# A change to a kernel

A Trainium2 kernel in Tile for eight cores. Each change is traced through the code before it is run; then its result is given, and at the end why.

## The inputs

From the reference program:

~~~python
D_MODEL = 1024
BATCH = 1
SEQ = 512
DEPTH = 1
GRID_W = 64
D_CONV = 512
CONV_K = 31
NA_HEADS = 8
NA_HEAD_DIM = 64
D_NA = NA_HEADS * NA_HEAD_DIM
D_IN = 2 * D_CONV + 3 * D_NA
D_MIX = D_CONV + D_NA
WIN_H = 8
WIN_W = 16
QB = WIN_W
KBW = 2 * WIN_W
N_COL_BLOCKS = GRID_W // QB
N_EXPERTS = 32
TOP_K = 4
D_FF = D_MODEL
SWIGLU_LIMIT = 7.0
SWIGLU_ALPHA = 1.702
MOE_BLOCK = 128
EPS = 1e-5
kernel_name = "hybrid_conformer_conv_natten2d_moe_encoder"
_drawn_inputs = setup_float32
def setup_float32(seed: int = 0) -> dict:
    key = jax.random.key(0)
    ks = jax.random.split(key, 22)
    def nrm(k, shape, scale):
        return jax.random.normal(k, shape, jnp.float32) * scale
    return {
        "x": nrm(ks[0], (BATCH, SEQ, D_MODEL), 1.0),
        "g_mix": 1.0 + nrm(ks[1], (DEPTH, D_MODEL), 0.02),
        "w_in": nrm(ks[2], (DEPTH, D_MODEL, D_IN), D_MODEL ** -0.5),
        "b_in": nrm(ks[3], (DEPTH, D_IN), 0.01),
        "conv_w": nrm(ks[4], (DEPTH, CONV_K, D_CONV), CONV_K ** -0.5),
        "conv_b": nrm(ks[5], (DEPTH, D_CONV), 0.01),
        "ln_g": 1.0 + nrm(ks[6], (DEPTH, D_CONV), 0.02),
        "ln_b": nrm(ks[7], (DEPTH, D_CONV), 0.01),
        "rpb": nrm(ks[8], (DEPTH, NA_HEADS, 2 * WIN_H - 1, 2 * WIN_W - 1), 0.02),
        "w_out": nrm(ks[9], (DEPTH, D_MIX, D_MODEL), D_MIX ** -0.5),
        "b_out": nrm(ks[10], (DEPTH, D_MODEL), 0.01),
        "g_ffn": 1.0 + nrm(ks[11], (DEPTH, D_MODEL), 0.02),
        "w_router": nrm(ks[12], (DEPTH, D_MODEL, N_EXPERTS), D_MODEL ** -0.5),
        "b_router": nrm(ks[13], (DEPTH, N_EXPERTS), 0.01),
        "w_gate": nrm(ks[14], (DEPTH, N_EXPERTS, D_MODEL, D_FF), D_MODEL ** -0.5),
        "b_gate": nrm(ks[15], (DEPTH, N_EXPERTS, D_FF), 0.01),
        "w_up": nrm(ks[16], (DEPTH, N_EXPERTS, D_MODEL, D_FF), D_MODEL ** -0.5),
        "b_up": nrm(ks[17], (DEPTH, N_EXPERTS, D_FF), 0.01),
        "w_down": nrm(ks[18], (DEPTH, N_EXPERTS, D_FF, D_MODEL), D_FF ** -0.5),
        "b_down": nrm(ks[19], (DEPTH, N_EXPERTS, D_MODEL), 0.01),
        "g_final": 1.0 + nrm(ks[20], (D_MODEL,), 0.02),
    }
def setup_float32(seed=0):
    import zlib
    import numpy as np
    out = dict(_drawn_inputs(seed))
    spreads = {}
    factors = {'ln_b': 4.794,
     'rpb': 4.608,
     'b_gate': 8.0,
     'b_up': 8.0,
     'b_down': 8.0,
     'g_final': 8.702,
     'b_in': 2.667}
    for name, (base, spread) in spreads.items():
        noise = np.random.default_rng([zlib.crc32(name.encode()), seed]).standard_normal(out[name].shape)
        drawn = base * np.exp(spread * noise) if base else spread * noise
        out[name] = __import__('jax').numpy.asarray(drawn.astype(out[name].dtype))
    for name, factor in factors.items():
        out[name] = (out[name] * factor).astype(out[name].dtype)
    return out
def setup_inputs():
    return {k: jnp.asarray(v).astype(jnp.bfloat16) for k, v in setup_float32(0).items()}
~~~

## The kernel

This version passes the check below. Lines that stand in the diff are not repeated here, as marked.

~~~python
import numpy as np
import ml_dtypes
import concourse.bass as bass
from concourse import mybir
F32 = mybir.dt.float32
BF = mybir.dt.bfloat16
ACT = mybir.ActivationFunctionType
ALU = mybir.AluOpType
AX = mybir.AxisListType
GROUPS = [list(range(8))]
CORES = ("core_a", "core_b", "hbm")
EPS = 1e-5
START = (0, 8, 24, 32)
def input_shard_spec():
    return {
        "conv_w": (None, None, CORES),
        "conv_b": (None, CORES),
        "rpb": (None, CORES, None, None),
        "w_gate": (None, CORES, None, None),
        "b_gate": (None, CORES, None),
        "w_up": (None, CORES, None, None),
        "b_up": (None, CORES, None),
        "w_down": (None, CORES, None, None),
    }
def _consts():
    idn = np.eye(128, dtype=np.float32)
    anti = idn[::-1]
    tri = np.triu(np.ones((128, 128), np.float32), 1)
    ones = np.ones((128, 128), np.float32)
    iota = np.tile(np.arange(128, dtype=np.float32), (128, 1))
    id2 = np.concatenate([np.eye(64), np.eye(64)], 0).astype(np.float32)
    masks = np.zeros((3, 128, 32), np.float32)
    for m, (n, st) in enumerate(((0, 0), (1, 8), (3, 32))):
        for p in range(128):
            qc = 15 - (p % 16)
            col = 16 * n + qc
            c0 = min(max(col - 8, 0), 48)
            kc = st + np.arange(32)
            masks[m, p] = np.where((kc >= c0) & (kc < c0 + 16), 0.0, -1e30)
    mk = masks.transpose(1, 0, 2).reshape(128, 96)
    return np.concatenate([idn, anti, tri, ones, iota, id2, mk], 1).astype(ml_dtypes.bfloat16)
def kernel(tc, ins, outs):
    nc = tc.nc
    out = outs[0]
    cst_d = nc.inline_tensor(_consts(), name="cst_tab")
    padrow = 96
    pad_np = np.zeros((15, padrow), np.float32).astype(ml_dtypes.bfloat16)
    x = ins["x"]
    xf = x.rearrange("o t d -> (o t) d")
# ... lines 50 to 56 stand in the diff
        def ps(shape, dt=F32):
            return pp.tile(shape, dt, name="ps", tag="ps")
        nhalf = cp.tile([128, 4], F32, name="nhalf")
# ... lines 60 to 66 stand in the diff
        tri = cst[:, 256:384]
        ones = cst[:, 384:512]
        iota = cst[:, 512:640]
        id2 = cst[:, 640:704]
        maskr = cst[:, 704:800]
        junk = wk.tile([128, 1024], BF, name="junk")
        nc.sync.dma_start(out=x_sb[:, 0, :], in_=xf[0:128, :])
# ... lines 74 to 85 stand in the diff
        for hh in range(2):
            nc.scalar.dma_start(out=cwr[0:31, 64 * hh:64 * hh + 64], in_=ins["conv_w"].rearrange("o k c -> (o k) c"))
        vr = cp.tile([16, 128], BF, name="vr")
        nc.vector.memset(vr[:], 0.0)
        biv = ins["b_in"].rearrange("o (j e) -> (o j) e", j=5)
        nc.sync.dma_start(out=vr[8:13, 0:64], in_=biv[:, bass.ds(pid * 64, 64)])
        nc.sync.dma_start(out=vr[8:13, 64:128], in_=biv[:, bass.ds(pid * 64, 64)])
        nc.sync.dma_start(out=vr[13:14, 0:64], in_=ins["conv_b"][:, :])
        nc.sync.dma_start(out=vr[0:4, :], in_=ins["ln_g"].rearrange("o (a p) -> (o a) p", p=128))
        nc.sync.dma_start(out=vr[4:8, :], in_=ins["ln_b"].rearrange("o (a p) -> (o a) p", p=128))
        rpad = dp.tile([16, padrow], BF, name="rpad")
        rsb = cp.tile([16, padrow], BF, name="rsb")
        nc.gpsimd.memset(rsb[:], 0.0)
        nc.gpsimd.dma_start(out=rsb[0:15, 32:63], in_=ins["rpb"].rearrange("o h a b -> (o h a) b"))
        onef = cp.tile([128, 128], F32, name="onef")
        nc.gpsimd.memset(onef[:], 1.0)
        onem = cp.tile([64, 64], F32, name="onem")
# ... lines 103 to 109 stand in the diff
        toep = cp.tile([128, 8, padrow], BF, name="toep")
        rp = rpad[:]
        src = bass.AP(tensor=rp.tensor, offset=rp.offset, ap=[[padrow, 8], [1, 16], [1, 8 * padrow]])
        bout = cp.tile([1, 1024], BF, name="bout")
        w_rt = cp.tile([128, 8, 32], BF, name="w_rt")
        b_rt = cp.tile([64, 32], BF, name="b_rt")
        bgu = cp.tile([72, 128], BF, name="bgu")
        b_dn = cp.tile([32, 1024], BF, name="b_dn")
        gfin = cp.tile([64, 1024], BF, name="gfin")
        x_own = wk.tile([64, 1024], BF, name="x_own")
        nc.sync.dma_start(out=x_own[:], in_=xf[bass.ds(pid * 64, 64), :])
        small = [
            (toep[:], src),
            (bgu[64:72, :], ins["g_ffn"].rearrange("o (k p) -> (o k) p", p=128)),
            (w_rt[:], ins["w_router"].rearrange("o (k p) e -> p (o k) e", p=128)),
            (bout[:], ins["b_out"][:, :]),
            (b_rt[:], ins["b_router"].broadcast_to([64, 32])),
            (bgu[0:32, :], ins["b_gate"].rearrange("o e (k p) -> (o e k) p", p=128)),
            (bgu[32:64, :], ins["b_up"].rearrange("o e (k p) -> (o e k) p", p=128)),
# ... lines 129 to 154 stand in the diff
        for _ in range(24):
            nc.tensor.matmul(pw[:], lhsT=warm[:, 0:128], rhs=warm[:], start=True, stop=True)
        idf = cp.tile([128, 128], F32, name="idf")
        nc.vector.tensor_copy(out=idf[:], in_=idn)
        gmf = cp.tile([128, 8], F32, name="gmf")
# ... lines 160 to 166 stand in the diff
        for j in (0, 1, 2, 3):
            pt = ps([128, 8, 128], BF)
            for k in range(8):
                nc.tensor.transpose(pt[:, k, :], x_sb[:, j, k::8], idn)
            nc.scalar.copy(xT[:, 0:4, 128 * j:128 * j + 128], pt[:, 0:4, :])
# ... lines 172 to 184 stand in the diff
            nc.vector.scalar_tensor_tensor(out=wl[:, k, :], in0=w_in[:, k, 0:2].rearrange("p j c -> p (j c)"), scalar=gmf[:, k:k + 1],
                                           in1=wh[:, k, 0:2].rearrange("p j c -> p (j c)"), op0=ALU.mult, op1=ALU.subtract)
        diag = wk.tile([128, 4, 128], F32, name="diag", tag="b2", bufs=8)
        for j in range(4):
            nc.vector.tensor_scalar(out=diag[:, j, :], in0=idf[:], scalar1=rst[:, j:j + 1], scalar2=None, op0=ALU.mult)
        whv = wh[:].rearrange("p k j c -> p k (j c)")
# ... lines 191 to 199 stand in the diff
        colv = cp.tile([128, 16], F32, name="colv")
        nc.vector.tensor_copy(out=colv[:], in_=pcol[:, 0:16])
        nc.vector.tensor_scalar(out=colv[:, 0:8], in0=pcol[:, 0:8], scalar1=0.5, scalar2=None, op0=ALU.mult)
        nc.vector.tensor_scalar(out=colv[:, 9:10], in0=pcol[:, 9:10], scalar1=0.5, scalar2=None, op0=ALU.mult)
        nc.vector.tensor_scalar(out=colv[:, 10:11], in0=pcol[:, 10:11], scalar1=0.125, scalar2=None, op0=ALU.mult)
        for k in range(8):
            nc.tensor.matmul(pqk[:], lhsT=whv[:, k, 128:256], rhs=xT[:, k, :], start=k == 0, stop=k == 7)
        for k in range(8):
            nc.tensor.matmul(pvt[:], lhsT=whv[:, k, 256:320], rhs=xT[:, k, :], start=k == 0, stop=k == 7)
        ag = wk.tile([128, 512], F32, name="ag", tag="b2", bufs=8)
        nc.vector.tensor_tensor(out=ag[:], in0=pag[:], in1=rsb_[:], op=ALU.mult)
        th = wk.tile([64, 512], F32, name="th", tag="b2", bufs=8)
        nc.scalar.activation(out=th[:], in_=ag[64:128], func=ACT.Tanh, bias=colv[64:128, 9:10], scale=0.5)
        a_sb = wk.tile([64, 512], F32, name="a_sb", tag="b2", bufs=8)
        nc.scalar.activation(out=a_sb[:], in_=ag[0:64], func=ACT.Identity, bias=colv[0:64, 8:9])
        qk = wk.tile([128, 512], F32, name="qk", tag="b2", bufs=8)
        nc.vector.tensor_tensor(out=qk[:], in0=pqk[:], in1=rsb_[:], op=ALU.mult)
# ... lines 217 to 224 stand in the diff
        nc.vector.tensor_tensor(out=v32[:], in0=pvt[:], in1=rsb_[0:64], op=ALU.mult)
        vT = wk.tile([64, 4, 8, 32], BF, name="vT", tag="b2", bufs=8)
        pvv = v32[:].rearrange("p (r c) -> p r c", c=64)
        for n in range(4):
            if n % 2:
                nc.scalar.activation(out=vT[:, n], in_=pvv[:, :, START[n]:START[n] + 32], func=ACT.Identity, bias=colv[0:64, 12:13])
            else:
                nc.vector.tensor_scalar(out=vT[:, n], in0=pvv[:, :, START[n]:START[n] + 32], scalar1=colv[0:64, 12:13], scalar2=None, op0=ALU.add)
        bias = cp.tile([128, 3, 8, 32], BF, name="bias")
        for m in range(3):
            nc.gpsimd.tensor_tensor(out=bias[:, m], in0=toep[:, :, (32, 24, 16)[m]:(64, 56, 48)[m]],
                                    in1=maskr[:, 32 * m:32 * m + 32].unsqueeze(1).broadcast_to([128, 8, 32]), op=ALU.add)
        ms = wk.tile([128, 4, 64], BF, name="ms")
        negm = cp.tile([128, 4], F32, name="negm")
        rsum = cp.tile([128, 4], F32, name="rsum")
        rinv = cp.tile([128, 4], F32, name="rinv")
# ... lines 241 to 252 stand in the diff
            nc.tensor.matmul(psc[:], lhsT=qT[:, 128 * n:128 * n + 128], rhs=kv[:, :, START[n]:START[n] + 32], start=False, stop=True)
            nc.vector.tensor_reduce(out=negm[:, n:n + 1], in_=psc[:], axis=AX.XY, op=ALU.max, negate=True)
            nc.scalar.activation(out=p_sb[:, n, :], in_=psc[:].rearrange("p a b -> p (a b)"), func=ACT.Exp, bias=negm[:, n:n + 1], accum_out=rsum[:, n:n + 1])
            nc.vector.reciprocal(out=rinv[:, n:n + 1], in_=rsum[:, n:n + 1])
        def ptrans(n):
            pt = ps([128, 2, 128], BF)
# ... lines 259 to 301 stand in the diff
            nc.scalar.activation(out=sq[:], in_=dlt[:], func=ACT.Square)
            pvar = ps([64, 1])
            for r in range(4):
                nc.tensor.matmul(pvar[:], lhsT=sq[:, r, :], rhs=onb[:], start=r == 0, stop=r == 3)
            rv = cp.tile([64, 1], F32, name="rv")
            nc.vector.tensor_scalar(out=rv[:], in0=pvar[:], scalar1=EPS, scalar2=None, op0=ALU.add)
            rsqrt_col(rv[:])
            rdg = cp.tile([64, 64], F32, name="rdg")
            nc.vector.tensor_scalar(out=rdg[:], in0=idf[0:64, 0:64], scalar1=rv[:], scalar2=None, op0=ALU.mult)
# ... lines 311 to 339 stand in the diff
        nc.vector.tensor_copy(out=bgf[:].rearrange("p e k -> p (e k)"), in_=pbg[:, 0:32])
        buf1 = cp.tile([128, 4, 8], F32, name="buf1")
# ... lines 342 to 349 stand in the diff
        h_sb = wk.tile([64, 1024], F32, name="h_sb", tag="b4", bufs=3)
        hss = cp.tile([64, 2], F32, name="hss")
        for hh in range(2):
            nc.vector.tensor_copy(out=h_sb[:, 512 * hh:512 * hh + 512], in_=ph[hh][:])
            nc.scalar.activation(out=junk[0:64, 512 * hh:512 * hh + 512], in_=ph[hh][:], func=ACT.Square, accum_out=hss[:, hh:hh + 1])
        hr = cp.tile([64, 1], F32, name="hr")
        nc.vector.tensor_tensor(out=hr[:], in0=hss[:, 0:1], in1=hss[:, 1:2], op=ALU.add)
        nc.vector.tensor_scalar(out=hr[:], in0=hr[:], scalar1=1.0 / 1024, scalar2=EPS, op0=ALU.mult, op1=ALU.add)
# ... lines 358 to 364 stand in the diff
            inc_a = cc.remote_dma_broadcast_einops(xall[:], xn2[:], remote_sem=cc.sems[0], repeat="R (n q) c -> S (R q) n c", sizes={"q": 16})
            px = ps([128, 8, 64])
            for k in range(8):
                nc.tensor.transpose(px[:, k, :], h_sb[:, 128 * k:128 * k + 128], idf[0:64, 0:64])
            xr = wk.tile([128, 2, 8, 64], BF, name="xr", tag="b2", bufs=8)
            nc.scalar.copy(xr[:, 0], px[:])
            nc.vector.tensor_tensor(out=xr[:, 1], in0=px[:], in1=xr[:, 0], op=ALU.subtract)
            plg = ps([64, 32])
            for i, (a_, b_) in enumerate(((0, 0), (0, 1), (1, 0))):
                for k in range(8):
                    nc.tensor.matmul(plg[:], lhsT=xr[:, a_, k, :], rhs=wrh[:, b_, k, :], start=i == 0 and k == 0, stop=i == 2 and k == 7)
            lg = cp.tile([64, 32], F32, name="lg")
            nc.vector.scalar_tensor_tensor(out=lg[:], in0=plg[:], scalar=hr[:], in1=b_rt[:], op0=ALU.mult, op1=ALU.add)
            t8 = cp.tile([64, 8], F32, name="t8")
            nc.vector.max(out=t8[:], in_=lg[:])
            nm = cp.tile([64, 1], F32, name="nm")
            nc.vector.tensor_scalar(out=nm[:], in0=t8[:, 0:1], scalar1=-1.0, scalar2=None, op0=ALU.mult)
            ex = cp.tile([64, 32], F32, name="ex")
            nc.scalar.activation(out=ex[:], in_=lg[:], func=ACT.Exp, bias=nm[:])
            gs = cp.tile([64, 1], F32, name="gs")
            gt = cp.tile([64, 32], F32, name="gt")
            nc.vector.scalar_tensor_tensor(out=gt[:], in0=lg[:], scalar=t8[:, 3:4], in1=ex[:], op0=ALU.is_ge, op1=ALU.mult, accum_out=gs[:])
            nc.vector.reciprocal(out=gs[:], in_=gs[:])
            nc.vector.tensor_scalar(out=gt[:], in0=gt[:], scalar1=gs[:], scalar2=None, op0=ALU.mult)
            pgt = ps([32, 64])
            nc.tensor.transpose(pgt[:], gt[:], idf[0:64, 0:64])
            nc.vector.tensor_copy(out=gT[:], in_=pgt[:])
            inc_b = cc.remote_dma_broadcast_einops(ga[:], gT[:], remote_sem=cc.sems[1], rearrange="R (S e) (n q) -> S e n R q", sizes={"q": 16})
            gTb = cp.tile([32, 64], BF, name="gTb")
            nc.vector.tensor_copy(out=gTb[:], in_=pgt[:])
            cc.wait_inc(cc.sems[1], inc_b, acquire=[ga[:]])
            cc.wait_inc(cc.sems[0], inc_a, acquire=[xall[:]])
        pgn = ps([128, 4, 4])
        for n in range(4):
            nc.tensor.transpose(pgn[:, n, :], ga[:, n].rearrange("e r q -> e (r q)"), idf[0:4, 0:4])
        gtok = cp.tile([128, 4, 4], F32, name="gtok")
# ... lines 401 to 406 stand in the diff
        for n in range(4):
# ... lines 408 to 413 stand in the diff
        P = wk.tile([128, 4, 4, 128], BF, name="P", tag="b5", bufs=2)
# ... lines 415 to 429 stand in the diff
            for n in range(4):
                nc.tensor.matmul(pgs[:, e:e + 1], lhsT=P[:, n, e, :], rhs=gtokb[:, n, e:e + 1], start=n == 0, stop=n == 3)
        gsl = cp.tile([128, 4], F32, name="gsl")
        nc.vector.tensor_scalar(out=gsl[:], in0=pgs[:], scalar1=0.5, scalar2=None, op0=ALU.mult)
        for e in range(4):
            pt = ps([128, 4, 128], BF)
# ... lines 436 to 452 stand in the diff
                for f in range(4):
                    fi = 4 * b + f
                    nc.vector.tensor_scalar(out=g1[:, f, :], in0=pgt_[:, f, :], scalar1=bgf[:, e, fi:fi + 1], scalar2=7.0, op0=ALU.add, op1=ALU.min)
                nc.scalar.activation(out=t1[:], in_=g1[:], func=ACT.Tanh, scale=0.851)
                for f in range(4):
                    fi = 4 * b + f
                    nc.scalar.activation(out=u1[:, f, :], in_=put_[:, f, :], func=ACT.Identity, bias=buf1[:, e, fi:fi + 1])
# ... lines 460 to 474 stand in the diff
                for e in range(4):
                    nc.tensor.matmul(py[:], lhsT=PT[:, e, n, :], rhs=y_sb[:, e, 512 * hh:512 * hh + 512], start=e == 0, stop=e == 3)
                if hh:
                    nc.vector.tensor_copy(out=ysend[:, n, 512:1024], in_=py[:])
                else:
                    nc.scalar.copy(ysend[:, n, 0:512], py[:])
        yr = wk.tile([64, 1024], BF, name="yr", tag="b2", bufs=8)
        with tc.collective(replica_groups=GROUPS, shared_outs=[yr[:]], shared_ins=[ysend[:]], sems=1) as cc:
            inc = cc.remote_dma_broadcast_einops(yr[:], ysend[:], remote_sem=cc.sems[0], reduce="R (S q) n c -> S (n q) c", op=ALU.add, sizes={"q": 16})
            cc.wait_inc(cc.sems[0], inc, acquire=[yr[:]], acquire_for_writing=[ysend[:]])
        fss = cp.tile([64, 2], F32, name="fss")
        fr = cp.tile([64, 1], F32, name="fr")
        hf = wk.tile([64, 1024], F32, name="hf", tag="b4", bufs=3)
        for hh in range(2):
            sl = slice(512 * hh, 512 * hh + 512)
            pb = ps([64, 512])
            nc.tensor.matmul(pb[:], lhsT=gTb[:], rhs=b_dn[:, sl], start=True, stop=True)
            nc.vector.tensor_tensor(out=h_sb[:, sl], in0=h_sb[:, sl], in1=pb[:], op=ALU.add)
        for hh in range(2):
            sl = slice(512 * hh, 512 * hh + 512)
            nc.vector.tensor_tensor(out=hf[:, sl], in0=h_sb[:, sl], in1=yr[:, sl], op=ALU.add)
            nc.scalar.activation(out=junk[0:64, sl], in_=hf[:, sl], func=ACT.Square, accum_out=fss[:, hh:hh + 1])
        nc.vector.tensor_tensor(out=fr[:], in0=fss[:, 0:1], in1=fss[:, 1:2], op=ALU.add)
        nc.vector.tensor_scalar(out=fr[:], in0=fr[:], scalar1=1.0 / 1024, scalar2=EPS, op0=ALU.mult, op1=ALU.add)
# ... lines 499 to 505 stand in the diff
        ov = out.rearrange("o (r n q) d -> (o r) q n d", r=8, n=4)
        for r in range(8):
            eng = nc.sync if r % 2 == 0 else nc.scalar
            eng.dma_start(out=ov[r], in_=oall[16 * r:16 * r + 16])
~~~

## The check

Each version is built for the chip and then run in the instruction-level simulator with its race detector on. The run must end, and the outputs must be finite and agree with the reference within bounds. A version can fail by a data race, a semaphore race, a deadlock, NaN or inf, wrong values, a read of memory that it has not written, or a refusal by the build. The simulator fills memory that was never written with NaN and refuses most reads of bytes that still belong to an earlier tile. Tile gives a tile its slot at its first write; tiles of one tag take their slots in the order in which the code first writes them, while other ready work may be reordered; a deadlock over slots is found when the kernel is built.

## Change 1, to the kernel above

~~~diff
--- before.py
+++ after.py
@@ -50,7 +50,7 @@
     with (
         tc.sbuf_pool(name="cp", bufs=1) as cp,
         tc.sbuf_pool(name="wk", bufs=1) as wk,
-        tc.sbuf_pool(name="wp", bufs=13) as wp,
+        tc.sbuf_pool(name="wp", bufs=14) as wp,
         tc.psum_pool(name="pp", bufs=8) as pp,
         tc.tile_pool(name="dp", bufs=1, space=bass.MemoryType.DRAM) as dp,
     ):
@@ -60,7 +60,7 @@
         nc.gpsimd.memset(nhalf[:], -0.5)
         def rsqrt_col(ap):
             nc.gpsimd.tensor_tensor(out=ap, in0=ap, in1=nhalf[0:ap.shape[0], 0:ap.shape[1]], op=ALU.pow)
-        x_sb = wk.tile([128, 4, 1024], BF, name="x_sb", tag="b8", bufs=4)
+        x_sb = wk.tile([128, 4, 1024], BF, name="x_sb", tag="b8", bufs=3)
         cst = cp.tile([128, 128 * 5 + 64 + 96], BF, name="cst")
         idn = cst[:, 0:128]
         anti = cst[:, 128:256]
@@ -74,12 +74,14 @@
         nc.scalar.dma_start(out=cst[:, 0:128], in_=cst_d[:, 0:128])
         nc.scalar.dma_start(out=x_sb[:, 1, :], in_=xf[128:256, :])
         nc.scalar.activation(out=junk[0:1, 0:4], in_=nhalf[0:1, :], func=ACT.Tanh)
+        nc.sync.dma_start(out=x_sb[:, 3, :], in_=xf[384:512, :])
+        nc.scalar.dma_start(out=x_sb[:, 2, :], in_=xf[256:384, :])
         pid = nc.sync.partition_id()
         w_in = wk.tile([128, 8, 5, 64], BF, name="w_in", tag="b5", bufs=2)
-        nc.sync.dma_start(out=w_in[:].rearrange("p k j c -> p (k j) c"),
-                          in_=ins["w_in"].rearrange("o (p k) (j e) -> p (o k j) e", k=8, j=5)[:, :, bass.ds(pid * 64, 64)])
-        nc.scalar.dma_start(out=x_sb[:, 2, :], in_=xf[256:384, :])
-        nc.sync.dma_start(out=x_sb[:, 3, :], in_=xf[384:512, :])
+        w_inv = ins["w_in"].rearrange("o (p k) (j e) -> p (o k j) e", k=8, j=5)
+        for hh in range(2):
+            nc.sync.dma_start(out=w_in[:, 4 * hh:4 * hh + 4].rearrange("p k j c -> p (k j) c"),
+                              in_=w_inv[:, 20 * hh:20 * hh + 20, bass.ds(pid * 64, 64)])
         gmg = cp.tile([128, 8], BF, name="gmg")
         nc.scalar.dma_start(out=gmg[:], in_=ins["g_mix"].rearrange("o (p k) -> p (o k)", k=8))
         cwr = cp.tile([32, 128], BF, name="cwr")
@@ -103,7 +105,7 @@
         nc.gpsimd.memset(onem[:], 1.0 / 512)
         onb = cp.tile([128, 1], BF, name="onb")
         nc.gpsimd.memset(onb[:], 1.0 / 512)
-        U = wk.tile([128, 544], BF, name="U")
+        U = wk.tile([128, 544], BF, name="U", tag="b1", bufs=6)
         nc.gpsimd.memset(U[:], 0.0)
         nc.gpsimd.dma_start(out=rpad[:], in_=rsb[:])
         nc.sync.dma_start(out=cst[:, 128:800], in_=cst_d[:, 128:800])
@@ -129,26 +131,43 @@
             (b_dn[:], ins["b_down"].rearrange("o e d -> (o e) d")),
             (gfin[:], ins["g_final"].rearrange("(o d) -> o d", o=1).broadcast_to([64, 1024])),
         ]
-        stream = []
-        def load_half(nm, src_, hh):
+        SYNC = mybir.DependencyInfo(mybir.DependencyClass.Sync, mybir.DependencyReason.DATA)
+        pieces, stream = [], []
+        def queue_half(nm, src_, hh):
             t = wp.tile([128, 8, 512], BF, name=nm, tag="w")
             for q in range(4):
-                d = nc.sync.dma_start(out=t[:, 2 * q:2 * q + 2, :], in_=src_[:, 2 * q:2 * q + 2, 512 * hh:512 * hh + 512])
+                pieces.append((t[:, 2 * q:2 * q + 2, :], src_[:, 2 * q:2 * q + 2, 512 * hh:512 * hh + 512]))
+            return t
+        def pump(n, after=None):
+            for o_, i_ in pieces[:n]:
+                d = nc.sync.dma_start(out=o_, in_=i_)
                 if len(stream) >= 4:
-                    tc.add_manual_dep(d.ins, stream[-4].ins.name, mybir.DependencyInfo(mybir.DependencyClass.Sync, mybir.DependencyReason.DATA), reason="bound the pieces in flight")
+                    tc.add_manual_dep(d.ins, stream[-4].ins.name, SYNC, reason="bound the pieces in flight")
+                if after is not None:
+                    tc.add_manual_dep(d.ins, after.ins.name, SYNC, reason="leave the queues to the exchange")
+                    after = None
                 stream.append(d)
                 if small:
-                    o_, i_ = small.pop(0)
-                    nc.sync.dma_start(out=o_, in_=i_)
-            return t
+                    o2, i2 = small.pop(0)
+                    nc.sync.dma_start(out=o2, in_=i2)
+            del pieces[:n]
         wov = ins["w_out"].rearrange("o (k p) d -> p (o k) d", p=128)
-        w_out = [load_half("w_out", wov, hh) for hh in range(2)]
-        wts = []
-        for e in range(4):
-            vs = [ins[nm][0, e].rearrange("(k p) f -> p k f", p=128) for nm in ("w_gate", "w_up", "w_down")]
-            g0, u0, g1_, u1_ = (load_half(f"w{i}", vs[i % 2], i // 2) for i in range(4))
-            d0, d1 = (load_half(f"wd{i}", vs[2], i) for i in range(2))
-            wts.append(((g0, g1_), (u0, u1_), (d0, d1)))
+        w_out = [queue_half("w_out", wov, hh) for hh in range(2)]
+        wv_ = [[ins[nm][0, e].rearrange("(k p) f -> p k f", p=128) for nm in ("w_gate", "w_up", "w_down")] for e in range(4)]
+        wgu, wdn = [None] * 4, [None] * 4
+        def queue_gu(e):
+            wgu[e] = [[queue_half(f"w{i}", wv_[e][i], b) for i in range(2)] for b in range(2)]
+        def queue_d(e):
+            wdn[e] = [queue_half("wd", wv_[e][2], b) for b in range(2)]
+        queue_gu(0)
+        queue_gu(1)
+        queue_d(0)
+        queue_gu(2)
+        queue_d(1)
+        queue_gu(3)
+        queue_d(2)
+        queue_d(3)
+        pump(24)
         warm = cp.tile([128, 256], BF, name="warm")
         nc.vector.memset(warm[:], 0.0)
         pw = ps([128, 256])
@@ -160,7 +179,7 @@
         nc.vector.tensor_copy(out=gmf[:], in_=gmg[:])
         ssq = cp.tile([128, 4], F32, name="ssq")
         rst = cp.tile([128, 4], F32, name="rst")
-        xT = wk.tile([128, 8, 512], BF, name="xT", tag="b8", bufs=4)
+        xT = wk.tile([128, 8, 512], BF, name="xT", tag="b8", bufs=3)
         wh = wk.tile([128, 8, 5, 64], BF, name="wh", tag="b5", bufs=2)
         wl = wk.tile([128, 8, 128], BF, name="wl", tag="b2", bufs=8)
         pcol = ps([128, 64], BF)
@@ -172,13 +191,15 @@
             nc.vector.tensor_copy(out=xT[:, 4:8, 128 * j:128 * j + 128], in_=pt[:, 4:8, :])
             nc.scalar.activation(out=junk[:], in_=x_sb[:, j, :], func=ACT.Square, accum_out=ssq[:, j:j + 1])
         nc.tensor.transpose(pcol[:, 16:47], cwr[0:31, :], cst[0:31, 0:31])
-        cwh = cp.tile([128, 31], F32, name="cwh")
-        nc.vector.tensor_scalar(out=cwh[:], in0=pcol[:, 16:47], scalar1=0.5, scalar2=None, op0=ALU.mult)
+        cwh = cp.tile([128, 32], F32, name="cwh")
+        nc.vector.memset(cwh[:], 0.0)
+        nc.vector.tensor_scalar(out=cwh[:, 0:31], in0=pcol[:, 16:47], scalar1=0.5, scalar2=None, op0=ALU.mult)
         nc.gpsimd.tensor_scalar(out=rst[:], in0=ssq[:], scalar1=1.0 / 1024, scalar2=EPS, op0=ALU.mult, op1=ALU.add)
         rsqrt_col(rst[:])
-        dg = wk.tile([128, 31, 64], BF, name="dg", tag="b4", bufs=3)
-        nc.gpsimd.tensor_tensor(out=dg[:], in0=id2.unsqueeze(1).broadcast_to([128, 31, 64]),
-                                in1=cwh[:].unsqueeze(2).broadcast_to([128, 31, 64]), op=ALU.mult)
+        dg = wk.tile([128, 16, 2, 64], BF, name="dg", tag="b4", bufs=3)
+        for hh in range(2):
+            nc.gpsimd.tensor_tensor(out=dg[:, 8 * hh:8 * hh + 8], in0=id2.unsqueeze(1).unsqueeze(1).broadcast_to([128, 8, 2, 64]),
+                                    in1=cwh[:].rearrange("p (h j) -> p j h", h=2)[:, 8 * hh:8 * hh + 8].unsqueeze(3).broadcast_to([128, 8, 2, 64]), op=ALU.mult)
         for k in range(8):
             nc.vector.tensor_scalar(out=wh[:, k], in0=w_in[:, k], scalar1=gmf[:, k:k + 1], scalar2=None, op0=ALU.mult)
         for k in range(8):
@@ -191,9 +212,9 @@
         pag, pqk, pvt, prs = ps([128, 512]), ps([128, 512]), ps([64, 512]), ps([128, 512])
         for k in range(8):
             nc.tensor.matmul(pag[:], lhsT=whv[:, k, 0:128], rhs=xT[:, k, :], start=k == 0, stop=False)
+        nc.tensor.matmul(prs[:], lhsT=onef[:], rhs=diag[:].rearrange("p j t -> p (j t)"), start=True, stop=True)
         for k in range(8):
             nc.tensor.matmul(pag[:], lhsT=wl[:, k, :], rhs=xT[:, k, :], start=False, stop=k == 7)
-        nc.tensor.matmul(prs[:], lhsT=onef[:], rhs=diag[:].rearrange("p j t -> p (j t)"), start=True, stop=True)
         rsb_ = wk.tile([128, 512], F32, name="rs_b", tag="b2", bufs=8)
         nc.scalar.copy(rsb_[:], prs[:])
         nc.tensor.transpose(pcol[:, 0:16], vr[:], cst[0:16, 0:16])
@@ -217,8 +238,8 @@
         nc.vector.scalar_tensor_tensor(out=th[:], in0=th[:], scalar=1.0, in1=a_sb[:], op0=ALU.add, op1=ALU.mult)
         nc.scalar.copy(U[0:64, 15:527], th[:])
         nc.vector.tensor_tensor(out=U[64:128, 15:527], in0=th[:], in1=U[0:64, 15:527], op=ALU.subtract)
-        qT = wk.tile([64, 512], BF, name="qT")
-        kT = wk.tile([64, 512], BF, name="kT")
+        qT = wk.tile([64, 512], BF, name="qT", tag="b1", bufs=6)
+        kT = wk.tile([64, 512], BF, name="kT", tag="b1", bufs=6)
         nc.scalar.activation(out=qT[:].rearrange("p (n i q) -> p n i q", n=4, q=16), in_=qk[0:64, :].rearrange("p (i n q) -> p n i q", n=4, q=16), func=ACT.Identity, bias=colv[0:64, 10:11], scale=0.125)
         nc.vector.tensor_scalar(out=kT[:], in0=qk[64:128, :], scalar1=colv[64:128, 11:12], scalar2=None, op0=ALU.add)
         v32 = wk.tile([64, 512], F32, name="v32", tag="b2", bufs=8)
@@ -241,12 +262,14 @@
         kv = kT[:].rearrange("p (i c) -> p i c", c=64)
         p_sb = wk.tile([128, 4, 256], BF, name="p_sb", tag="b2", bufs=8)
         pT_sb = wk.tile([128, 4, 2, 128], BF, name="pT_sb", tag="b2", bufs=8)
-        v_sb = wk.tile([128, 8, 64], BF, name="v_sb")
+        v_sb = wk.tile([128, 8, 64], BF, name="v_sb", tag="b1", bufs=6)
         vTf = vT[:].rearrange("p n r c -> p (n r c)")
-        pcv = ps([64, 512])
+        pcv, pcx = ps([128, 512]), ps([128, 16])
         def conv_taps(lo, hi):
             for j in range(lo, hi):
-                nc.tensor.matmul(pcv[:], lhsT=dg[:, j, :], rhs=U[:, j:j + 512], start=j == 0, stop=j == 30)
+                w_ = dg[:, j].rearrange("p h c -> p (h c)")
+                nc.tensor.matmul(pcv[:], lhsT=w_, rhs=U[:, j:j + 512], start=j == 0, stop=j == 15)
+                nc.tensor.matmul(pcx[:], lhsT=w_, rhs=U[:, j + 512:j + 528], start=j == 0, stop=j == 15)
         def scores(n):
             psc = ps([128, 8, 32])
             nc.tensor.matmul(psc[:], lhsT=anti, rhs=bias[:, (0, 1, 1, 2)[n]], start=True, stop=False)
@@ -259,43 +282,58 @@
             for hh in range(2):
                 nc.tensor.transpose(pt[:, hh, :], p_sb[:, n, 128 * hh:128 * hh + 128], idn)
             nc.vector.tensor_copy(out=pT_sb[:, n], in_=pt[:])
-        scores(0)
-        scores(1)
+        for n in range(3):
+            scores(n)
         pv = ps([128, 8, 64], BF)
         for i in range(8):
             nc.tensor.transpose(pv[:, i, :], vTf[:, 128 * i:128 * i + 128], cst[0:64, 0:64])
         nc.vector.tensor_copy(out=v_sb[:], in_=pv[:])
-        conv_taps(0, 31)
-        scores(2)
+        conv_taps(0, 5)
         scores(3)
-        cT = wk.tile([64, 512], F32, name="cT", tag="b2", bufs=8)
-        nc.scalar.activation(out=cT[:], in_=pcv[:], func=ACT.Identity, bias=colv[0:64, 13:14])
+        for n in range(3):
+            ptrans(n)
+        conv_taps(5, 11)
+        ptrans(3)
         po = ps([128, 4, 64])
-        for n in range(4):
-            ptrans(n)
         for n in range(4):
             for hh in range(2):
                 nc.tensor.matmul(po[:, n, :], lhsT=pT_sb[:, n, hh, :], rhs=v_sb[:, 2 * n + hh, :], start=hh == 0, stop=hh == 1)
             nc.vector.tensor_scalar(out=ms[:, n, :], in0=po[:, n, :], scalar1=rinv[:, n:n + 1], scalar2=None, op0=ALU.mult)
+        conv_taps(11, 16)
+        clo = wk.tile([64, 512], F32, name="clo", tag="b2", bufs=8)
+        nc.scalar.copy(clo[:, 0:496], pcv[64:128, 16:512])
+        nc.vector.tensor_copy(out=clo[:, 496:512], in_=pcx[64:128, :])
+        cT = wk.tile([64, 512], F32, name="cT", tag="b2", bufs=8)
+        nc.vector.scalar_tensor_tensor(out=cT[:], in0=pcv[0:64, :], scalar=colv[0:64, 13:14], in1=clo[:], op0=ALU.add, op1=ALU.add)
         cr = wk.tile([64, 8, 64], F32, name="cr", tag="b2", bufs=8)
         mr = wk.tile([16, 8, 4, 64], BF, name="mr", tag="b4", bufs=3)
         ph = [ps([64, 512]), ps([64, 512])]
         for hh in range(2):
             nc.tensor.matmul(ph[hh][:], lhsT=cst[0:64, 0:64], rhs=x_own[:, 512 * hh:512 * hh + 512], start=True, stop=False)
             nc.tensor.matmul(ph[hh][:], lhsT=ones[0:1, 0:64], rhs=bout[:, 512 * hh:512 * hh + 512], start=False, stop=False)
-        pw2 = ps([128, 256])
-        for _ in range(30):
-            nc.tensor.matmul(pw2[:], lhsT=warm[:, 0:128], rhs=warm[:], start=True, stop=True)
         with tc.collective(replica_groups=GROUPS, shared_outs=[cr[:], mr[:]], sems=2) as cc:
+            inc_b = cc.remote_dma_broadcast_einops(mr[:], ms[:], remote_sem=cc.sems[1], rearrange="R (S q) n c -> S q R n c")
             inc_a = cc.remote_dma_broadcast_einops(cr[:], cT[:], remote_sem=cc.sems[0], rearrange="R c (S t) -> S c R t")
-            inc_b = cc.remote_dma_broadcast_einops(mr[:], ms[:], remote_sem=cc.sems[1], rearrange="R (S q) n c -> S q R n c")
+            cc.wait_inc(cc.sems[1], inc_b, acquire=[mr[:]])
             cc.wait_inc(cc.sems[0], inc_a, acquire=[cr[:]])
+            pm = ps([64, 8, 4, 16], BF)
+            for r in range(8):
+                for n in range(4):
+                    nc.tensor.transpose(pm[:, r, n, :], mr[:, r, n, :], cst[0:16, 0:16])
+            pmv = pm[:].rearrange("p r n q -> p r (n q)")
+            mA = wk.tile([128, 4, 64], BF, name="mA")
+            nc.vector.tensor_copy(out=mA[0:64], in_=pmv[:, 0::2, :])
+            nc.scalar.copy(mA[64:128], pmv[:, 1::2, :])
+            for hh in range(2):
+                for r in range(4):
+                    nc.tensor.matmul(ph[hh][:], lhsT=mA[:, r, :], rhs=w_out[hh][:, 4 + r, :], start=False, stop=False)
             pmu = ps([64, 64])
             for r in range(8):
                 nc.tensor.matmul(pmu[:], lhsT=onem[:], rhs=cr[:, r, :], start=r == 0, stop=r == 7)
             mu = cp.tile([64, 64], F32, name="mu")
-            nc.vector.tensor_copy(out=mu[:], in_=pmu[:])
-            dlt = cp.tile([128, 4, 64], F32, name="dlt")
+            arrived = nc.vector.tensor_copy(out=mu[:], in_=pmu[:])
+            pump(1000, after=arrived)
+            dlt = wk.tile([128, 4, 64], F32, name="dlt", tag="b1", bufs=6)
             for b in range(2):
                 nc.vector.tensor_tensor(out=dlt[64 * b:64 * b + 64], in0=cr[:, b::2, :], in1=mu[:].unsqueeze(1).broadcast_to([64, 4, 64]), op=ALU.subtract)
             sq = cp.tile([128, 4, 64], BF, name="sq")
@@ -311,29 +349,19 @@
             ry = ps([128, 64])
             nc.tensor.matmul(ry[:], lhsT=onef[0:64, :], rhs=rdg[:], start=True, stop=True)
             nc.vector.tensor_tensor(out=dlt[:], in0=dlt[:], in1=ry[:].unsqueeze(1).broadcast_to([128, 4, 64]), op=ALU.mult)
-            thz = cp.tile([128, 4, 64], F32, name="thz")
+            thz = wk.tile([128, 4, 64], F32, name="thz", tag="b1", bufs=6)
+            zz = wk.tile([128, 4, 64], F32, name="zz", tag="b1", bufs=6)
             for r in range(4):
-                nc.vector.tensor_scalar(out=dlt[:, r], in0=dlt[:, r], scalar1=colv[:, r:r + 1], scalar2=colv[:, 4 + r:5 + r], op0=ALU.mult, op1=ALU.add)
-            nc.scalar.activation(out=thz[:], in_=dlt[:], func=ACT.Tanh)
-            nc.vector.scalar_tensor_tensor(out=thz[:], in0=thz[:], scalar=1.0, in1=dlt[:], op0=ALU.add, op1=ALU.mult)
-            mT = wk.tile([128, 3, 4, 64], BF, name="mT")
+                nc.scalar.activation(out=thz[:, r], in_=dlt[:, r], func=ACT.Tanh, scale=colv[:, r:r + 1], bias=colv[:, 4 + r:5 + r])
+                nc.vector.tensor_scalar(out=zz[:, r], in0=dlt[:, r], scalar1=colv[:, r:r + 1], scalar2=colv[:, 4 + r:5 + r], op0=ALU.mult, op1=ALU.add)
+            nc.vector.scalar_tensor_tensor(out=thz[:], in0=thz[:], scalar=1.0, in1=zz[:], op0=ALU.add, op1=ALU.mult)
+            mT = wk.tile([128, 2, 4, 64], BF, name="mT", tag="b1", bufs=6)
             nc.vector.tensor_copy(out=mT[:, 0], in_=thz[:])
             nc.vector.tensor_tensor(out=mT[:, 1], in0=thz[:], in1=mT[:, 0], op=ALU.subtract)
             for hh in range(2):
                 for s_ in range(2):
                     for r in range(4):
-                        nc.tensor.matmul(ph[hh][:], lhsT=mT[:, s_, r, :], rhs=w_out[hh][:, r, :], start=False, stop=False)
-            cc.wait_inc(cc.sems[1], inc_b, acquire=[mr[:]])
-            pm = ps([64, 8, 4, 16], BF)
-            for r in range(8):
-                for n in range(4):
-                    nc.tensor.transpose(pm[:, r, n, :], mr[:, r, n, :], cst[0:16, 0:16])
-            pmv = pm[:].rearrange("p r n q -> p r (n q)")
-            nc.vector.tensor_copy(out=mT[0:64, 2], in_=pmv[:, 0::2, :])
-            nc.scalar.copy(mT[64:128, 2], pmv[:, 1::2, :])
-        for hh in range(2):
-            for r in range(4):
-                nc.tensor.matmul(ph[hh][:], lhsT=mT[:, 2, r, :], rhs=w_out[hh][:, 4 + r, :], start=False, stop=r == 3)
+                        nc.tensor.matmul(ph[hh][:], lhsT=mT[:, s_, r, :], rhs=w_out[hh][:, r, :], start=False, stop=s_ == 1 and r == 3)
         pbg = ps([128, 72], BF)
         nc.tensor.transpose(pbg[:], bgu[:], cst[0:72, 0:72])
         bgf = cp.tile([128, 4, 8], F32, name="bgf")
@@ -342,8 +370,8 @@
         nc.vector.tensor_scalar(out=buf1[:].rearrange("p e k -> p (e k)"), in0=pbg[:, 32:64], scalar1=1.0, scalar2=None, op0=ALU.add)
         gff = cp.tile([128, 8], F32, name="gff")
         nc.vector.tensor_copy(out=gff[:], in_=pbg[:, 64:72])
-        wrg = cp.tile([128, 8, 32], F32, name="wrg")
-        wrh = cp.tile([128, 2, 8, 32], BF, name="wrh")
+        wrg = wk.tile([128, 8, 32], F32, name="wrg", tag="b1", bufs=6)
+        wrh = wk.tile([128, 2, 8, 32], BF, name="wrh", tag="b1", bufs=6)
         nc.gpsimd.tensor_tensor(out=wrg[:], in0=w_rt[:], in1=gff[:].unsqueeze(2).broadcast_to([128, 8, 32]), op=ALU.mult)
         nc.gpsimd.tensor_copy(out=wrh[:, 0], in_=wrg[:])
         nc.gpsimd.tensor_tensor(out=wrh[:, 1], in0=wrg[:], in1=wrh[:, 0], op=ALU.subtract)
@@ -358,7 +386,7 @@
         rsqrt_col(hr[:])
         xn2 = wk.tile([64, 1024], BF, name="xn2", tag="b2", bufs=8)
         nc.vector.tensor_scalar(out=xn2[:], in0=h_sb[:], scalar1=hr[:], scalar2=None, op0=ALU.mult)
-        xall = wk.tile([128, 4, 1024], BF, name="xall", tag="b8", bufs=4)
+        xall = wk.tile([128, 4, 1024], BF, name="xall", tag="b8", bufs=3)
         ga = cp.tile([4, 4, 8, 16], F32, name="ga")
         gT = cp.tile([32, 64], F32, name="gT")
         with tc.collective(replica_groups=GROUPS, shared_outs=[xall[:], ga[:]], sems=2) as cc:
@@ -401,6 +429,7 @@
         nc.vector.tensor_copy(out=gtok[:], in_=pgn[:])
         gtokb = cp.tile([128, 4, 4], BF, name="gtokb")
         nc.vector.tensor_copy(out=gtokb[:], in_=pgn[:])
+        nreg = [nc.tensor.shape_register(e) for e in range(4)]
         mk = cp.tile([128, 4, 4], BF, name="mk")
         nc.vector.tensor_scalar(out=mk[:], in0=gtok[:], scalar1=0.0, scalar2=None, op0=ALU.is_gt)
         ppos = ps([128, 4, 4])
@@ -408,6 +437,11 @@
             for m in range(n):
                 nc.tensor.matmul(ppos[:, n, :], lhsT=ones, rhs=mk[:, m, :], start=m == 0, stop=False)
             nc.tensor.matmul(ppos[:, n, :], lhsT=tri, rhs=mk[:, n, :], start=n == 0, stop=True)
+        pct = ps([1, 4])
+        for n in range(4):
+            nc.tensor.matmul(pct[:], lhsT=ones[:, 0:1], rhs=mk[:, n, :], start=n == 0, stop=n == 3)
+        cnt = cp.tile([1, 4], mybir.dt.int32, name="cnt")
+        nc.vector.tensor_scalar(out=cnt[:], in0=pct[:], scalar1=1.0, scalar2=128.0, op0=ALU.max, op1=ALU.min)
         pos = cp.tile([128, 4, 4], F32, name="pos")
         nc.vector.scalar_tensor_tensor(out=pos[:], in0=mk[:], scalar=-1000.0, in1=ppos[:], op0=ALU.mult, op1=ALU.add)
         nc.vector.tensor_scalar(out=pos[:], in0=pos[:], scalar1=1000.0, scalar2=None, op0=ALU.add)
@@ -415,15 +449,21 @@
         for n in range(4):
             for e in range(4):
                 nc.vector.tensor_scalar(out=P[:, n, e, :], in0=iota, scalar1=pos[:, n, e:e + 1], scalar2=None, op0=ALU.is_equal)
-        xg = wk.tile([128, 8, 512], BF, name="xg", tag="b8", bufs=4)
-        for k in range(8):
-            pg_ = ps([128, 512])
-            for n in range(4):
-                nc.tensor.matmul(pg_[:], lhsT=xall[:, n, 128 * k:128 * k + 128], rhs=P[:, n].rearrange("p e s -> p (e s)"), start=n == 0, stop=n == 3)
+        for e in range(4):
+            v = nc.tensor.value_load(cnt[0:1, e:e + 1], min_val=1, max_val=128)
+            nc.tensor.move_shape([nreg[e]], [[(1, v)]])
+        xg = wk.tile([128, 8, 512], BF, name="xg", tag="b8", bufs=3)
+        for k in range(8):
+            pg_ = ps([128, 4, 128])
+            for e in range(4):
+                for n in range(4):
+                    nc.tensor.matmul(pg_[:, e, :].shape_from_register(nreg[e]), lhsT=xall[:, n, 128 * k:128 * k + 128],
+                                     rhs=P[:, n, e, :].shape_from_register(nreg[e]), start=n == 0, stop=n == 3)
+            pgf = pg_[:].rearrange("p e s -> p (e s)")
             if k % 2:
-                nc.vector.tensor_scalar(out=xg[:, k, :], in0=pg_[:], scalar1=gff[:, k:k + 1], scalar2=None, op0=ALU.mult)
+                nc.vector.tensor_scalar(out=xg[:, k, :], in0=pgf, scalar1=gff[:, k:k + 1], scalar2=None, op0=ALU.mult)
             else:
-                nc.scalar.activation(out=xg[:, k, :], in_=pg_[:], func=ACT.Copy, scale=gff[:, k:k + 1])
+                nc.scalar.activation(out=xg[:, k, :], in_=pgf, func=ACT.Copy, scale=gff[:, k:k + 1])
         pgs = ps([128, 4])
         PT = wk.tile([128, 4, 4, 128], BF, name="PT", tag="b5", bufs=2)
         for e in range(4):
@@ -436,17 +476,17 @@
             for n in range(4):
                 nc.tensor.transpose(pt[:, n, :], P[:, n, e, :], idn)
             nc.scalar.copy(PT[:, e], pt[:])
-        y_sb = wk.tile([128, 4, 1024], BF, name="y_sb", tag="b8", bufs=4)
+        y_sb = wk.tile([128, 4, 1024], BF, name="y_sb", tag="b8", bufs=3)
         hT = [wk.tile([128, 8, 128], BF, name=f"hT{i}", tag="b2", bufs=8) for i in range(2)]
-        for e in range(4):
-            wg, wu, wd = wts[e]
+        def gate_up(e):
             hte = hT[e % 2]
             for b in range(2):
                 pgt_, put_ = ps([128, 4, 128]), ps([128, 4, 128])
-                for (pt_, w_) in ((pgt_, wg), (put_, wu)):
+                for pt_, w_ in zip((pgt_, put_), wgu[e][b]):
                     for f in range(4):
                         for k in range(8):
-                            nc.tensor.matmul(pt_[:, f, :], lhsT=w_[b][:, k, 128 * f:128 * f + 128], rhs=xg[:, k, 128 * e:128 * e + 128], start=k == 0, stop=k == 7)
+                            nc.tensor.matmul(pt_[:, f, :].shape_from_register(nreg[e]), lhsT=w_[:, k, 128 * f:128 * f + 128],
+                                             rhs=xg[:, k, 128 * e:128 * e + 128].shape_from_register(nreg[e]), start=k == 0, stop=k == 7)
                 g1 = wk.tile([128, 4, 128], F32, name="g1", tag="b2", bufs=8)
                 u1 = wk.tile([128, 4, 128], F32, name="u1", tag="b2", bufs=8)
                 t1 = wk.tile([128, 4, 128], F32, name="t1", tag="b2", bufs=8)
@@ -460,15 +500,25 @@
                 nc.gpsimd.tensor_scalar(out=u1[:], in0=u1[:], scalar1=-6.0, scalar2=8.0, op0=ALU.max, op1=ALU.min)
                 nc.vector.scalar_tensor_tensor(out=g1[:], in0=t1[:], scalar=1.0, in1=g1[:], op0=ALU.add, op1=ALU.mult)
                 nc.vector.tensor_tensor(out=hte[:, 4 * b:4 * b + 4, :], in0=g1[:], in1=u1[:], op=ALU.mult)
+        def down(e):
+            hte = hT[e % 2]
             for hh in range(2):
                 py = ps([128, 512])
                 for f in range(8):
-                    nc.tensor.matmul(py[:], lhsT=hte[:, f, :], rhs=wd[hh][:, f, :], start=f == 0, stop=f == 7)
+                    nc.tensor.matmul(py[:], lhsT=hte[:, f, :], rhs=wdn[e][hh][:, f, :], start=f == 0, stop=f == 7)
                 if hh:
                     nc.vector.tensor_scalar(out=y_sb[:, e, 512:1024], in0=py[:], scalar1=gsl[:, e:e + 1], scalar2=None, op0=ALU.mult)
                 else:
                     nc.scalar.activation(out=y_sb[:, e, 0:512], in_=py[:], func=ACT.Copy, scale=gsl[:, e:e + 1])
-        ysend = wk.tile([128, 4, 1024], BF, name="ysend", tag="b8", bufs=4)
+        gate_up(0)
+        gate_up(1)
+        down(0)
+        gate_up(2)
+        down(1)
+        gate_up(3)
+        down(2)
+        down(3)
+        ysend = wk.tile([128, 4, 1024], BF, name="ysend", tag="b8", bufs=3)
         for n in range(4):
             for hh in range(2):
                 py = ps([128, 512])
@@ -499,7 +549,7 @@
         rsqrt_col(fr[:])
         fin = wk.tile([64, 1024], BF, name="fin", tag="b2", bufs=8)
         nc.vector.scalar_tensor_tensor(out=fin[:], in0=hf[:], scalar=fr[:], in1=gfin[:], op0=ALU.mult, op1=ALU.mult)
-        oall = wk.tile([128, 4, 1024], BF, name="oall", tag="b8", bufs=4)
+        oall = wk.tile([128, 4, 1024], BF, name="oall", tag="b8", bufs=3)
         with tc.collective(replica_groups=GROUPS, shared_outs=[oall[:]], sems=1) as cc:
             inc = cc.remote_dma_broadcast_einops(oall[:], fin[:], remote_sem=cc.sems[0], repeat="R (n q) c -> S (R q) n c", sizes={"q": 16})
             cc.wait_inc(cc.sems[0], inc, acquire=[oall[:]])
~~~

### Trace

1. The hunks, in order.
 - `wp` goes from 13 to 14 slots; tag `b8` goes from 4 to 3.
 - The `x_sb` loads move earlier and the `w_in` load is split in two.
 - `U` joins tag `b1` (6 slots).
 - Weights go through `queue_half`/`pump`: 24 pieces now, the rest after `arrived`.
 - `cwh` grows to 32 columns and `dg` becomes `[128, 16, 2, 64]`.
 - The `prs` matmul moves between the two `pag` groups.
 - `qT`, `kT`, `v_sb` join `b1`.
 - The conv becomes 16 double taps in `pcv` and `pcx`, with `clo` and `cT` after it; scores and transposes are interleaved.
 - The sends are swapped, `mA` is new, `mr` is used before `cr`, and the warm matmuls go.
 - `dlt`, `thz`, `zz`, `mT`, `wrg`, `wrh` go to `b1`.
 - `nreg`, `pct`, `cnt`, `value_load` and `move_shape` are new.
 - `pg_`, `pgt_` and `put_` are written through `shape_from_register`.
 - The expert loop becomes a `gate_up`/`down` pipeline.

2. Space. `wp` gains 8 × 512 × 2 = 8192 B and `b8` loses 4 × 1024 × 2 = 8192 B. `b1` costs 6 × 1088 = 6528 B. It replaces separate `U` (1088), `qT`, `kT`, `v_sb` (3072), `mT` (1536), `dlt` and `thz` (2048), and `wrg` and `wrh` (2048), 9792 B in all. `mA` adds 512 B and `dg` at 4096 B equals `h_sb` in `b4`. The total falls.

3. `w_in` halves. `w_inv` has 8 × 5 = 40 middle rows. `hh=0` takes rows 0 to 19 into k 0..3, and `hh=1` takes rows 20 to 39 into k 4..7. All of `w_in` is written.

4. Conv. Is every tap used once, at the right shift? `"p (h j) -> p j h"` with h=2 pairs tap j with tap j+16. At j=0 the pair is taps 0 and 16; at j=7 it is 7 and 23; at j=15 it is 15 and 31, and column 31 of `cwh` holds the memset's zero. The upper 64 rows at column t+16 hold the sum of w[16+j]·U[j+t+16], which is the missing half for output t. `clo[:, 0:496]` takes `pcv` columns 16..511, and `clo[:, 496:512]` takes `pcx` columns 0..15, positions 512..527. The highest U index is 15+527 = 542, inside 544. `cT` adds `pcv[0:64]`, the bias and `clo`, with one PSUM tensor input. The arithmetic holds.

5. Conv groups interleave with score and transpose matmuls. Does a `start=True` elsewhere clear their bits? By the Trainium skill (PSUM) a zero region is one bank. Every `ps` tile owns a slot padded to a bank, and `pcv` and `pcx` are separate tiles. No clearing crosses.

6. `b8` with 3 slots: `x_sb`, `xT`, `xall` fill it. `xg` takes the slot of `x_sb`, `y_sb` that of `xT`, `ysend` that of `xall` (last read by the gather) and `oall` that of `xg` (last read in `gate_up(3)`). Each predecessor is finished without needing its successor.

7. `b1` with 6 slots: `U`, `qT`, `kT`, `v_sb`, `dlt`, `thz`. Then `zz`, `mT`, `wrg` and `wrh` take, in some order, the slots of `U` (conv ended), `qT`, `kT` and `v_sb`. The attention is over before the collective's data arrives, so no cycle forms. In `b2`, `clo` is the twelfth tile and takes the slot of one already consumed. Later, `hT0` and `hT1` stay live and g1, u1, t1 rotate.

8. Weights: 14 slots. `w_out` (2), gu0 (4), gu1 (4), d0 (2) and half of gu2 (2) fill them. The other half of gu2 waits for `w_out`, d1 and half of gu3 for gu0, the rest of gu3 and d2 for gu1, and d3 for d0. Consumption is gu0, gu1, d0, gu2, d1, gu3, d2, d3, so each release precedes the need. `pump(24)` covers `w_out` and gu0, six halves of four pieces. The projection therefore does not need the piece that waits on `arrived`.

9. `mr` and `cr`: both waits with `acquire` stand before the `pm` transposes and the `cr` reads. `sems[1]` still counts `inc_b` and `sems[0]` still counts `inc_a`. `ph[hh]` starts at the `x_own` matmul, takes `mA` with `stop=False`, and ends at `stop=s_ == 1 and r == 3`. `thz[:, r]` applies per-partition scale and bias on ScalarE, which the Trainium skill (ScalarE) allows, and `zz` holds the same affine for the product.

10. Token counts. `pct[0, e]` sums `mk` over 4 × 128 tokens. `cnt` clamps that to 1..128 as int32, and `move_shape([nreg[e]], [[(1, v)]])` gives step 1 and count v. There are 512 × 4 = 2048 routed pairs over 32 experts, a mean of 64. At least one expert has v ≤ 64, and v below 128 is the ordinary case.

11. The gather under a short shape. `nc.tensor.matmul(pg_[:, e, :].shape_from_register(nreg[e]), ...)` writes columns 0..v−1 of each 128-column block, for every n. With v = 64, bytes 0..255 of each 512 B block are written and 256..511 are not. The reader is `in0=pgf` or `in_=pgf`, with `pgf = pg_[:].rearrange("p e s -> p (e s)")`: all 512 columns. Does anything write columns v..127 of `pg_` first? The printed loop goes from `pg_ = ps([128, 4, 128])` to the matmuls to the read, with no memset between. `start=True` does not help: the Trainium skill (PSUM) states that first_mm clears bits, not data, and bytes not written keep their old data.

12. Could those columns be harmless by value? Formerly P's zero columns gave zeros. Now they hold an earlier tile's leftover, for example `px`, `plg` or `pgn`, or the NaN fill. Finite leftovers would stay in unused slots: columns of `xg` become rows of `py`, and `gsl` is zero there because `pgs` still uses full `P`. That explains the intent, but it concerns values only. The bytes belong to an earlier tile in the bank, and the check refuses such a read. If a byte was never written, it is NaN, and NaN × 0 stays NaN.

13. Same pattern in `gate_up`: `pt_[:, f, :].shape_from_register(nreg[e])` writes v columns. Then `in0=pgt_[:, f, :]` and `in_=put_[:, f, :]` read all 128. The fault repeats for every f, b and e, later than step 11.

14. Does Tile's dependency tracking matter? It orders the matmuls before the readers, so no race arises, but ordering does not write the missing columns. Whether the simulator credits a register-shaped write with its static extent cannot be read from the lines; this is the remaining doubt.

15. Weighing. Slots, conv indices, waits and accumulation groups close. The first fault met is k=0 of the gather loop: ScalarE reads all 512 columns of `pg_` through `pgf` while the matmuls wrote only `cnt` columns per expert. It is independent of the schedule, since some expert has at most 64 tokens. The forecast is a refused read of stale or unwritten PSUM bytes. NaN is the second possibility, and a pass only if leftovers are tolerated.

Verdict before the run: it reads memory that it has not written, or goes out of bounds (chance of passing: 24 in 100).

### Result

The version read memory that it had not written, or went out of bounds.

~~~text
concourse.bass_interp.WorkerFailure: Worker process crashed during simulation: 1 (exit code 1), 2 (exit code 1), 3 (exit code 1), 4 (exit code 1), 5 (exit code 1), 6 (exit code 1), 7 (exit code 1), 8 (exit code 1)
Worker 1 raised RuntimeError: Attempt to read data for psum tensor ps_898 (id: 36) accessed memory that's potentially conflicting with
- ps_255 (line 58, id: 3)
- ps_457 (line 58, id: 18)
- ps_515 (line 58, 
~~~

## Trying a fix

Steps 11 to 13 found this fault. The message names "psum tensor ps_898 (id: 36)", whose read meets bytes of ps_255, ps_457 and ps_515 before the text is cut. All come from `ps` (line 58), and ps_898 is likely a `pg_`. The same slip in `pgt_` and `put_` is mended too.

~~~diff
--- before.py
+++ after.py
@@ -456,4 +456,5 @@
         for k in range(8):
             pg_ = ps([128, 4, 128])
+            nc.vector.memset(pg_[:], 0.0)
             for e in range(4):
                 for n in range(4):
@@ -483,4 +484,6 @@
             for b in range(2):
                 pgt_, put_ = ps([128, 4, 128]), ps([128, 4, 128])
+                nc.vector.memset(pgt_[:], 0.0)
+                nc.vector.memset(put_[:], 0.0)
                 for pt_, w_ in zip((pgt_, put_), wgu[e][b]):
                     for f in range(4):
~~~

Each memset writes the whole tile before its short matmuls, so columns v to 127 belong to the tile and hold zero; `start=True` later clears bits, not data. Zero columns of `xg` leave finite values in the unused slots, which `gsl` and `PT` cancel. The tiles keep their order and no space is added. The first writer is now VectorE, ordered by Tile before TensorE. A second fault hidden behind the first, such as a race in the later loops, is the main risk. Chance of passing: 82 in 100.

The patched version passed the check.

The run shows no read in the patched version that the simulator refuses for meeting bytes of an earlier tile. The patched version was not run on a chip. The memsets cure the fault and keep every short matmul. They add VectorE writes, and each tile's first matmul now waits for its memset. One sentence before the run was wrong: the zero columns of `xg` are not what keeps the unused slots finite. The `gate_up` matmuls read `xg` through `shape_from_register(nreg[e])`, so they never take those columns. The unused slots get their values from the memsets of `pgt_` and `put_`, with the biases added after them. The gather and `gate_up` hunks ran together, so neither is proven alone. The code shows no other place to mend.

## Why change 1 failed

The deciding rule is the check's own: most reads of bytes that still belong to an earlier tile are refused, whatever their value, and this read is one of them. Before the change each gather matmul wrote all 512 columns and each `gate_up` matmul all 128 of its block, with zeros wherever `P` was zero, so reader and writer had the same width.

On a chip the Trainium skill (PSUM) says that unwritten bytes keep their old data. Finite leftovers would stay in slots where `gsl` and `PT` are zero and be harmless. A NaN or inf that reached those slots would survive the multiplication. Whether a chip would meet one is unclear, and it was not run.

The trace in hindsight. Steps 10 and 11 decided it, and both hold: a count below 128, then a full-width read through `pgf` with no wider write before it. Recounted: `b1` is 6 × 1088 = 6528 bytes against 9792 before, the weights fill 14 slots, and the highest `U` index is 542. Step 14's doubt is settled: the simulator does not credit a register-shaped write with its full extent. Step 12's choice of leftover tiles was a guess. Step 12 is also wrong that the leftover columns of `xg` become rows of `py`: the `gate_up` matmuls read only `cnt` columns of each `xg` block. What reaches the unused rows of `py` is what stands past the count in `pgt_` and `put_`, the place of step 13. The read of `pg_` is refused all the same. Counting the `ps(` calls from one in code order, id 36 is likely the first `pg_`, and ids 3 and 18 are likely the first input-transpose `pt` and the `ptrans(0)` tile. Step 13's second place, `pgt_` and `put_`, was not reached by the failing run; in the patched version a memset writes each of these tiles in full first. What the other steps found closed agrees with the pass in the simulator.

To carry over. When a change shortens a matmul's output with a runtime shape register, compare the columns written with the columns the next reader takes, and check that earlier writes of that PSUM tile, in one piece or several, cover the rest, or shorten the read as well. `start=True` clears bits, not data, outside the columns written.
